# A change to a kernel

A Trainium2 kernel in Tile. Each change is traced through the code before it is run; then its result is given, and at the end why.

## The inputs

From the reference program:

~~~python
D_MODEL = 2048
BATCH = 1
SEQ = 256
DEPTH = 2
HEAD_DIM = 128
N_HEADS_NSA = 8
N_KV_NSA = 2
N_HEADS_SB = 8
D_MIX = (N_HEADS_NSA + N_HEADS_SB) * HEAD_DIM
ROPE_DIM = HEAD_DIM // 4
ROPE_THETA = 500000.0
CMP_BLOCK = 32
CMP_STRIDE = 16
CMP_HIDDEN = 256
SLC_BLOCK = 64
SLC_TOP_N = 16
WINDOW = 512
Q_BLOCK = 128
N_BRANCH = 3
D_FF = ((8 * D_MODEL + 3 * 256 - 1) // (3 * 256)) * 256
EPS = 1e-6
NEG_INF = -1e30
FORCE_SCORE = 1e4
NEG_SCORE = -1e4
SPLIT_SIZES = [N_HEADS_NSA * HEAD_DIM] + [N_KV_NSA * HEAD_DIM] * 6 + [N_BRANCH * N_HEADS_NSA] + [N_HEADS_SB * HEAD_DIM] * 3
D_IN = sum(SPLIT_SIZES)
kernel_name = 'hybrid_nsa_stickbreaking_trunk'
_drawn_inputs = setup_inputs
def setup_inputs(seed: int = 0) -> dict:
    key = jax.random.key(seed)
    ks = jax.random.split(key, 16)
    f32 = jnp.float32
    def nrm(k, shape, scale):
        return jax.random.normal(k, shape, f32) * scale
    L = DEPTH
    return {
        'x': nrm(ks[0], (BATCH, SEQ, D_MODEL), 1.0),
        'positions': jnp.broadcast_to(jnp.arange(SEQ, dtype=jnp.int32)[None, :], (BATCH, SEQ)),
        'norm_mix': 1.0 + nrm(ks[1], (L, D_MODEL), 0.02),
        'w_in': nrm(ks[2], (L, D_MODEL, D_IN), D_MODEL ** -0.5),
        'b_gate': nrm(ks[3], (L, N_BRANCH * N_HEADS_NSA), 0.01),
        'cmp_pos': nrm(ks[4], (L, CMP_BLOCK, HEAD_DIM), 0.1),
        'w_cmp_k1': nrm(ks[5], (L, CMP_BLOCK * HEAD_DIM, CMP_HIDDEN), (CMP_BLOCK * HEAD_DIM) ** -0.5),
        'w_cmp_k2': nrm(ks[6], (L, CMP_HIDDEN, HEAD_DIM), CMP_HIDDEN ** -0.5),
        'w_cmp_v1': nrm(ks[7], (L, CMP_BLOCK * HEAD_DIM, CMP_HIDDEN), (CMP_BLOCK * HEAD_DIM) ** -0.5),
        'w_cmp_v2': nrm(ks[8], (L, CMP_HIDDEN, HEAD_DIM), CMP_HIDDEN ** -0.5),
        'norm_grp': 1.0 + nrm(ks[9], (L, D_MIX), 0.02),
        'w_out': nrm(ks[10], (L, D_MIX, D_MODEL), D_MIX ** -0.5),
        'norm_ffn': 1.0 + nrm(ks[11], (L, D_MODEL), 0.02),
        'w_gate': nrm(ks[12], (L, D_MODEL, D_FF), D_MODEL ** -0.5),
        'w_up': nrm(ks[13], (L, D_MODEL, D_FF), D_MODEL ** -0.5),
        'w_down': nrm(ks[14], (L, D_FF, D_MODEL), D_FF ** -0.5),
        'norm_final': 1.0 + nrm(ks[15], (D_MODEL,), 0.02),
    }
def setup_inputs(seed=0):
    import zlib
    import numpy as np
    out = dict(_drawn_inputs(seed))
    spreads = {}
    factors = {'b_gate': 8.0, 'norm_grp': 2.755, 'norm_ffn': 3.888, 'norm_final': 2.746}
    for name, (base, spread) in spreads.items():
        noise = np.random.default_rng([zlib.crc32(name.encode()), seed]).standard_normal(out[name].shape)
        drawn = base * np.exp(spread * noise) if base else spread * noise
        out[name] = jnp.asarray(drawn.astype(out[name].dtype))
    for name, factor in factors.items():
        out[name] = (out[name] * factor).astype(out[name].dtype)
    return out
~~~

## The kernel

This version passes the check below.

~~~python
from contextlib import ExitStack
import concourse.bass as bass
import concourse.tile as tile
from concourse import mybir
from concourse._compat import with_exitstack
F32 = mybir.dt.float32
F32R = mybir.dt.float32r
I32 = mybir.dt.int32
AF = mybir.ActivationFunctionType
OP = mybir.AluOpType
AX = mybir.AxisListType.X
P = 128
D = 2048
S = 256
DEPTH = 2
D_IN = 5656
D_FF = 5632
KT = D // P
NFF = D_FF // 512
KFF = D_FF // P
NCMP = 15
EPS = 1e-6
NEG = -1e30
SCALE = 128 ** -0.5
EXPLN = "natural_log_exp_and_others"
SILU = "silu_and_others"
FF_PARTS = [(0, 6), (6, 11)]
C_ID, C_NEG, C_CNEG, C_COK, C_D1, C_D0, C_MT, C_BM, C_INV, C_END = (
    0, 128, 384, 416, 448, 960, 1472, 1728, 1732, 1748)
IN_CHUNKS = [
    ("ck", [(1024, 256), (2560, 24)]),
    ("cv", [(1280, 256)]),
    ("k", [(1536, 128), (2048, 128), (1664, 128), (2176, 128)]),
    ("v", [(1792, 128), (2304, 128), (1920, 128), (2432, 128)]),
    ("qn0", [(0, 512)]),
    ("qn1", [(512, 512)]),
    ("sq0", [(2584, 512)]),
    ("sk0", [(3608, 512)]),
    ("sv0", [(4632, 512)]),
    ("sq1", [(3096, 512)]),
    ("sk1", [(4120, 512)]),
    ("sv1", [(5144, 512)]),
]
class Item:
    def __init__(self, mat, name, cols, kts, k0, k1):
        self.mat, self.name, self.cols, self.kts = mat, name, cols, kts
        self.k0, self.k1 = k0, k1
        self.first, self.last = kts[0] == k0, kts[-1] == k1 - 1
        self.w = sum(c[1] for c in cols)
        self.n = len(kts) * self.w
def plan():
    def tiles(mat, name, cols, k1, k0=0):
        w = sum(c[1] for c in cols)
        step = max(1, min(4, 1024 // w))
        return [Item(mat, name, cols, list(range(k, min(k1, k + step))), k0, k1) for k in range(k0, k1, step)]
    main = {name: tiles("w_in", name, cols, KT) for name, cols in IN_CHUNKS}
    ck = tiles("w_cmp_k1", "wk", [(0, 256)], 32)
    cv = tiles("w_cmp_v1", "wv", [(0, 256)], 32)
    seq = []
    for name, _ in IN_CHUNKS:
        for j, t in enumerate(main[name]):
            seq.append(t)
            if name == "k" and ck and j >= 1:
                seq.append(ck.pop(0))
            elif name == "v" and j == 0:
                seq += ck
                ck = []
            elif (name == "v" and j >= 4) or name == "qn0":
                if cv:
                    seq.append(cv.pop(0))
    o = [tiles("w_out", f"o{c}", [(512 * c, 512)], KT) for c in range(4)]
    seq += o[0][:6] + o[1][:6] + o[0][6:] + o[1][6:] + o[2] + o[3]
    for c0, c1 in FF_PARTS:
        for c in range(c0, c1):
            for m, n in (("w_gate", "g"), ("w_up", "u")):
                seq += tiles(m, f"{n}{c}", [(512 * c, 512)], KT)
        for c in range(4):
            seq += tiles("w_down", f"d{c}", [(512 * c, 512)], 4 * c1, 4 * c0)
    off = 0
    for t in seq:
        t.off = off
        off += P * t.n
    return seq, off
def pi_parts(scale, bits, n):
    from fractions import Fraction
    rest = Fraction(2 * 314159265358979323846264338327950288419716939937510582097494459230781640628620899,
                    10 ** 80) * scale
    out = []
    for _ in range(n):
        e = 0
        while rest >= Fraction(2) ** (e + 1):
            e += 1
        while rest < Fraction(2) ** e:
            e -= 1
        q = Fraction(2) ** (e - bits + 1)
        part = (rest // q) * q
        out.append(float(part))
        rest -= part
    return out
@with_exitstack
def trunk(ctx: ExitStack, tc: tile.TileContext, x, positions, cst, gT, gfin, bgate, posT, w2, ws, out):
    nc = tc.nc
    V, A, T = nc.vector, nc.scalar, nc.tensor
    items, total = plan()
    seq = [(l, t) for l in range(DEPTH) for t in items]
    cp = ctx.enter_context(tc.tile_pool(name="cp", bufs=1))
    hp = ctx.enter_context(tc.tile_pool(name="hp", bufs=1))
    xp = ctx.enter_context(tc.tile_pool(name="xp", bufs=5))
    wp = ctx.enter_context(tc.tile_pool(name="wp", bufs=4))
    sm = ctx.enter_context(tc.tile_pool(name="sm", bufs=4))
    ps = ctx.enter_context(tc.tile_pool(name="ps", bufs=1, space=bass.MemoryType.PSUM))
    ctx.enter_context(tc.manual_schedule())
    def acc():
        return ps.tile([P, 512], F32, tag="acc", name="acc", bufs=4)
    def tmp_ps():
        return ps.tile([P, 512], F32, tag="t", name="tps", bufs=3)
    def o_ps():
        return ps.tile([P, 512], F32, tag="o", name="ops", bufs=1)
    AHEAD_DMA, AHEAD_SPLIT = 5, 3
    raw, parts = {}, {}
    ptr = [0, 0]
    def load_next():
        i = ptr[0]
        l, t = seq[i]
        r = wp.tile([P, 1024], F32, tag="raw", name="raw", bufs=5)
        nc.sync.dma_start(r[:, :t.n], bass.AP(tensor=ws[l].tensor, offset=ws[l].offset + t.off,
                                              ap=[[t.n, P], [1, t.n]]))
        raw[i] = r
        ptr[0] += 1
    def split_next():
        i = ptr[1]
        n = seq[i][1].n
        r = raw.pop(i)
        hi = wp.tile([P, 1024], F32R, tag="hi", name="hi", bufs=4)
        lo = wp.tile([P, 1024], F32R, tag="lo", name="lo", bufs=4)
        A.activation(hi[:, :n], r[:, :n], AF.Copy)
        V.tensor_tensor(lo[:, :n], r[:, :n], hi[:, :n].bitcast(F32), op=OP.subtract)
        parts[i] = (hi, lo)
        ptr[1] += 1
    def prefetch(i):
        while ptr[0] < min(len(seq), i + 1 + AHEAD_DMA):
            if ptr[1] < ptr[0] - 4:
                split_next()
            load_next()
        while ptr[1] < min(len(seq), i + 1 + AHEAD_SPLIT):
            split_next()
    active = []
    def spawn(g):
        active.append(g)
    def start(g):
        next(g)
        active.append(g)
    def step(lst):
        for g in list(lst):
            try:
                next(g)
            except StopIteration:
                lst.remove(g)
    def drain():
        while active:
            step(active)
    flags = set()
    cs = cp.tile([P, C_END], F32, name="cs")
    gt = cp.tile([P, 3 * DEPTH, KT], F32, name="gt")
    bgb = cp.tile([P, DEPTH, 24], F32, name="bgb")
    pT = cp.tile([P, DEPTH, 32], F32, name="pT")
    w2t = cp.tile([P, DEPTH, 2, 2, P], F32, name="w2t")
    posi = cp.tile([P, 3], I32, name="posi")
    h = hp.tile([P, 2, D], F32, name="h")
    ident = cs[:, C_ID:C_ID + P]
    mneg = cs[:, C_NEG:C_NEG + 256]
    cneg = cs[:, C_CNEG:C_CNEG + 32].rearrange("p (a b) -> p a b", a=2)
    cok = cs[:, C_COK:C_COK + 32].rearrange("p (a b) -> p a b", a=2)
    keep1 = cs[:, C_D1:C_D1 + 512]
    keep0 = cs[:, C_D0:C_D0 + 512]
    mT = cs[:, C_MT:C_MT + 256].rearrange("p (a b) -> p a b", a=2)
    bm = cs[:, C_BM:C_BM + 4]
    inv = cs[:, C_INV:C_INV + 16]
    def quad(c):
        return slice(512 * c, 512 * c + 512)
    nc.sync.dma_start(cs[:, :P], cst[:, :P])
    nc.sync.dma_start(gt, gT)
    xs = x.rearrange("o (t p) d -> p (o t) d", p=P)
    for c in range(4):
        nc.sync.dma_start(h[:, :, quad(c)], xs[:, :, quad(c)])
        if c < 3:
            load_next()
    nc.sync.dma_start(cs[:, P:], cst[:, P:])
    nc.sync.dma_start(bgb, bass.AP(tensor=bgate.tensor, offset=bgate.offset, ap=[[0, P], [24, DEPTH], [1, 24]]))
    nc.sync.dma_start(pT, posT)
    nc.sync.dma_start(w2t, w2)
    V.memset(posi, 0)
    for t in range(2):
        nc.sync.dma_start(posi[:, t:t + 1], bass.AP(tensor=positions.tensor, offset=positions.offset + P * t,
                                                    ap=[[1, P], [1, 1]]))
    for g in range(2):
        nc.sync.dma_start(posi[NCMP * g:NCMP * g + NCMP, 2:3],
                          bass.AP(tensor=positions.tensor, offset=positions.offset + 31,
                                  ap=[[16, NCMP], [1, 1]]))
    cc = cp.tile([P, 3, 32], F32, name="cc")
    sn = cp.tile([P, 3, 32], F32, name="sn")
    def tables():
        MAGIC = 1.5 * 2.0 ** 23
        PI = 3.1415925
        pf = sm.tile([P, 3], F32, name="pf", bufs=1)
        ang = sm.tile([P, 3, 16], F32, name="ang", bufs=1)
        nn = sm.tile([P, 3, 16], F32, name="nn", bufs=1)
        V.tensor_copy(pf, posi)
        V.tensor_tensor(ang, pf[:, :, None].to_broadcast([P, 3, 16]), inv[:, None, :].to_broadcast([P, 3, 16]),
                        op=OP.mult)
        for scale, bits, n in ((4096, 7, 8), (1, 12, 4)):
            V.tensor_scalar(nn, ang, 1.0 / (6.283185307179586 * scale), None, op0=OP.mult)
            V.tensor_scalar(nn, nn, MAGIC, None, op0=OP.add)
            V.tensor_scalar(nn, nn, -MAGIC, None, op0=OP.add)
            for p in pi_parts(scale, bits, n):
                V.scalar_tensor_tensor(ang, nn, -p, ang, op0=OP.mult, op1=OP.add)
        yield
        c2 = sm.tile([P, 3, 16], F32, name="c2", bufs=1)
        V.tensor_scalar(c2, ang, 1.5707963267948966, None, op0=OP.add)
        V.tensor_scalar(nn, c2, PI, None, op0=OP.is_gt)
        V.scalar_tensor_tensor(c2, nn, -6.283185307179586, c2, op0=OP.mult, op1=OP.add)
        V.tensor_scalar(ang, ang, -PI, PI, op0=OP.max, op1=OP.min)
        V.tensor_scalar(c2, c2, -PI, PI, op0=OP.max, op1=OP.min)
        yield
        for half in range(2):
            sl = slice(16 * half, 16 * half + 16)
            A.activation(cc[:, :, sl], c2, AF.Sin)
            A.activation(sn[:, :, sl], ang, AF.Sin, scale=2.0 * half - 1.0)
        A.preload_act_table_set(EXPLN)
    def rope(X, tmp, idx, np_=P):
        n = X.shape[1]
        cb = cc[:np_, idx:idx + 1, :].to_broadcast([np_, n, 32])
        t = tmp[:np_, :2 * n * 32].rearrange("p (b n d) -> p b n d", b=2, n=n)
        V.tensor_tensor(t[:, 0], X[:, :, 0:32], cb, op=OP.mult)
        V.tensor_tensor(t[:, 1, :, 0:16], X[:, :, 16:32],
                        sn[:np_, idx:idx + 1, 0:16].to_broadcast([np_, n, 16]), op=OP.mult)
        V.tensor_tensor(t[:, 1, :, 16:32], X[:, :, 0:16],
                        sn[:np_, idx:idx + 1, 16:32].to_broadcast([np_, n, 16]), op=OP.mult)
        V.tensor_tensor(X[:, :, 0:32], t[:, 0], t[:, 1], op=OP.add)
    def rsqrt_a(ss, v, r, count):
        V.tensor_scalar(v, ss, 1.0 / count, EPS, op0=OP.mult, op1=OP.add)
    def rsqrt_b(v, r):
        A.activation(r, v, AF.Ln)
        A.activation(r, r, AF.Exp, scale=-0.5)
    def rsqrt_c(v, r, q):
        V.tensor_tensor(q, r, r, op=OP.mult)
        V.tensor_tensor(q, q, v, op=OP.mult)
        V.tensor_scalar(q, q, -0.5, 1.5, op0=OP.mult, op1=OP.add)
        V.tensor_tensor(r, r, q, op=OP.mult)
    class Norm:
        def __init__(self):
            self.ss = sm.tile([P, 2, 4], F32, tag="nss", name="nss", bufs=2)
            self.r = sm.tile([P, 2], F32, tag="nr", name="nr", bufs=2)
        def square(self, c, scr):
            for t in range(2):
                A.activation(scr, h[:, t, quad(c)], AF.Square, accum_out=self.ss[:, t, c:c + 1])
        def finish(self):
            v = sm.tile([P, 2], F32, tag="nv", name="nv", bufs=2)
            q = sm.tile([P, 2], F32, tag="nq", name="nq", bufs=2)
            V.tensor_reduce(v, self.ss, axis=AX, op=OP.add)
            rsqrt_a(v, v, self.r, D)
            rsqrt_b(v, self.r)
            rsqrt_c(v, self.r, q)
    def new_x():
        return [None] * 4
    def xt_alloc(X, c):
        X[c] = (xp.tile([P, 4, S], F32R, tag="xh", name="xh", bufs=5),
                xp.tile([P, 4, S], F32R, tag="xl", name="xl", bufs=5))
    def xt_half(X, c, t, src, g, tmp):
        pt = tmp_ps()
        for j in range(4):
            T.transpose(pt[:, j * P:(j + 1) * P], src[:, j * P:(j + 1) * P], ident)
        xh, xl = X[c]
        sl = slice(t * P, t * P + P)
        tv = tmp.rearrange("p (a b) -> p a b", a=4)
        V.tensor_tensor(tv, pt.rearrange("p (a b) -> p a b", a=4),
                        g[:, 4 * c:4 * c + 4, None].to_broadcast([P, 4, P]), op=OP.mult)
        A.activation(xh[:, :, sl], tv, AF.Copy)
        V.tensor_tensor(xl[:, :, sl], tv, xh[:, :, sl].bitcast(F32), op=OP.subtract)
    tmpp = ctx.enter_context(tc.tile_pool(name="tmpp", bufs=1))
    def tmp512(name="scr"):
        return tmpp.tile([P, 512], F32, tag="scr", name=name, bufs=3)
    def xt_gen(X, c, srcs, g, ready=None):
        if ready is not None:
            while ready not in flags:
                yield
        xt_alloc(X, c)
        for t in range(2):
            xt_half(X, c, t, srcs(t), g, tmp512())
            yield
    def mm(i, accs, X):
        it = seq[i][1]
        hi, lo = parts[i]
        for j, kt in enumerate(it.kts):
            xh, xl = X(kt)
            sl = slice(j * it.w, (j + 1) * it.w)
            for t in range(2):
                o = accs[t][:, :it.w]
                a = xh[:, kt % 4, t * P:t * P + P]
                b = xl[:, kt % 4, t * P:t * P + P]
                T.matmul(o, a, hi[:, sl], start=(kt == it.k0), stop=False)
                T.matmul(o, a, lo[:, sl], start=False, stop=False)
                T.matmul(o, b, hi[:, sl], start=False, stop=(kt == it.k1 - 1))
    norm = Norm()
    X = new_x()
    for c in range(4):
        norm.square(c, tmp512())
        xt_alloc(X, c)
        for t in range(2):
            xt_half(X, c, t, h[:, t, quad(c)], gt[:, 0, :], tmp512())
    A.preload_act_table_set(EXPLN)
    norm.finish()
    spawn(tables())
    pos = 0
    for l in range(DEPTH):
        g_mix, g_grp, g_ffn = gt[:, 3 * l, :], gt[:, 3 * l + 1, :], gt[:, 3 * l + 2, :]
        flags.clear()
        with ExitStack() as actx:
            ap = actx.enter_context(tc.tile_pool(name=f"ap{l}", bufs=1))
            r = norm.r
            rq = sm.tile([P, 2], F32, tag="rq", name="rq", bufs=2)
            def big(name):
                return ap.tile([P, 1024], F32, tag="big", name=name, bufs=9)
            def nat(name="nat"):
                return ap.tile([P, 512], F32, tag="nat", name=name, bufs=4)
            def w512(name):
                return ap.tile([P, 512], F32, tag="w", name=name, bufs=8)
            gates = ap.tile([P, 2, 24], F32, name="gates")
            pc = ap.tile([P, 2, 4, 32], F32, name="pc")
            hrep = ap.tile([P, 2, 2, 4, 32], F32, name="hrep")
            kcT = ap.tile([P, 2, 16], F32, name="kcT")
            vcb = ap.tile([P, 2, 4, P], F32, name="vcb")
            kc = ap.tile([32, P], F32, name="kc")
            rt = ap.tile([P, 256], F32, name="rt")
            big_t = {}
            on = {}
            def prep():
                V.memset(pc, 0.0)
                V.memset(hrep, 0.0)
                V.memset(kcT, 0.0)
                V.tensor_scalar(rq, r, SCALE, None, op0=OP.mult)
                yield
            def evac(dst, src, t, s):
                if t == 0:
                    A.activation(dst, src, AF.Copy, scale=s[:, t:t + 1])
                else:
                    V.tensor_scalar(dst, src, s[:, t:t + 1], None, op0=OP.mult)
            flat = {}
            def c_chunk(which, accs):
                ns = []
                for t in range(2):
                    n = nat()
                    evac(n[:, :256], accs[t][:, :256], t, r)
                    ns.append(n)
                    if which == "ck":
                        V.scalar_tensor_tensor(gates[:, t, :], accs[t][:, 256:280], r[:, t:t + 1], bgb[:, l, :],
                                               op0=OP.mult, op1=OP.add)
                yield
                if which == "ck":
                    A.activation(gates, gates, AF.Exp, scale=-1.0)
                    V.tensor_scalar(gates, gates, 1.0, None, op0=OP.add)
                    V.reciprocal(gates, gates)
                pt = tmp_ps()
                for g in range(2):
                    for t in range(2):
                        T.transpose(pt[:, g * 256 + t * P:g * 256 + t * P + P], ns[t][:, g * P:(g + 1) * P], ident)
                tT = nat("tT")
                A.activation(tT, pt, AF.Copy)
                yield
                while which == "cv" and "wk" not in flags:
                    yield
                fr = ap.tile([P, 32, 60], F32R, tag="fr", name="fr", bufs=1)
                for a in range(2):
                    ft = w512("ft")
                    fv = ft[:, :480].rearrange("p (j g m) -> p j g m", j=16, g=2)
                    src = tT.rearrange("p (g m j) -> p j g m", g=2, m=16)[:, :, :, a:a + NCMP]
                    V.tensor_tensor(fv, src, pT[:, l, 16 * a:16 * a + 16][:, :, None, None].to_broadcast(
                        [P, 16, 2, NCMP]), op=OP.add)
                    f3 = ft[:, :480].rearrange("p (j n) -> p j n", j=16)
                    sl = slice(16 * a, 16 * a + 16)
                    A.activation(fr[:, sl, 0:30], f3, AF.Copy)
                    V.tensor_tensor(fr[:, sl, 30:60], f3, fr[:, sl, 0:30].bitcast(F32), op=OP.subtract)
                    yield
                flat[which] = fr
            def cmp_mm(i, o, fr):
                it = seq[i][1]
                hi, lo = parts[i]
                for j, kt in enumerate(it.kts):
                    sl = slice(j * 256, j * 256 + 256)
                    T.matmul(o[:60, :256], fr[:, kt, :], hi[:, sl], start=(kt == 0), stop=False)
                    T.matmul(o[:60, :256], fr[:, kt, :], lo[:, sl], start=False, stop=(kt == 31))
            def c_tail(which, o):
                k = 0 if which == "ck" else 1
                hs = w512("hs")
                A.activation(hs[:60, :256], o[:60, :256], AF.Copy)
                yield
                pt = tmp_ps()
                for j in range(2):
                    T.transpose(pt[:, j * 60:j * 60 + 60], hs[:60, j * P:(j + 1) * P], ident[:60, :60])
                pv = pt[:, :120].rearrange("p (j n) -> p j n", j=2)
                ht = w512("ht")
                u = ht[:, 0:60].rearrange("p (j n) -> p j n", j=2)
                y = ht[:, 64:124].rearrange("p (j n) -> p j n", j=2)
                A.activation(u, pv[:, :, 0:30], AF.Copy)
                V.tensor_tensor(u, u, pv[:, :, 30:60], op=OP.add)
                V.tensor_tensor(y, u, u, op=OP.mult)
                V.tensor_scalar(y, y, 0.044715, 1.0, op0=OP.mult, op1=OP.add)
                V.tensor_tensor(y, y, u, op=OP.mult)
                yield
                A.activation(y, y, AF.Exp, scale=-2.0 * 0.7978845608028654)
                V.tensor_scalar(y, y, 1.0, None, op0=OP.add)
                V.reciprocal(y, y)
                V.tensor_tensor(u, u, y, op=OP.mult)
                yield
                if k == 0:
                    pk = tmp_ps()
                    for j in range(2):
                        T.matmul(pk[:30, :P], u[:, j, :], w2t[:, l, 0, j, :], start=(j == 0), stop=(j == 1))
                    A.activation(kc[:30, :], pk[:30, :P], AF.Copy)
                    rope(kc[:30, None, :], rt, 2, 30)
                    yield
                    pk = tmp_ps()
                    T.transpose(pk[:, :30], kc[:30, :], ident[:30, :30])
                    A.activation(kcT[:, :, 0:NCMP], pk[:, :30].rearrange("p (g n) -> p g n", g=2), AF.Copy)
                else:
                    for j in range(2):
                        V.tensor_copy(hrep[:, j, :, :, 0:NCMP],
                                      u[:, j, :].rearrange("p (g n) -> p g n", g=2)[:, :, None, :].to_broadcast(
                                          [P, 2, 4, NCMP]))
                    yield
                    pk = tmp_ps()
                    for g in range(2):
                        for j in range(2):
                            T.matmul(pk[:, g * P:(g + 1) * P], hrep[:, j, g].rearrange("p r n -> p (r n)"),
                                     w2t[:, l, 1, j, :], start=(j == 0), stop=(j == 1))
                    for g in range(2):
                        V.tensor_tensor(vcb[:, g], pk[:, None, g * P:(g + 1) * P].to_broadcast([P, 4, P]),
                                        bm[:, :, None].to_broadcast([P, 4, P]), op=OP.mult)
                flags.add(which)
            def qk_chunk(name, accs):
                sc = rq if name[0] == "q" or name[:2] == "sq" else r
                ns = []
                for t in range(2):
                    n = nat()
                    evac(n, accs[t], t, sc)
                    ns.append(n)
                yield
                if name[0] != "s":
                    for t in range(2):
                        rope(ns[t].rearrange("p (n d) -> p n d", n=4), rt, t)
                    yield
                dst = big(name)
                dv = dst.rearrange("p (n s) -> p n s", n=4)
                for t in range(2):
                    pt = tmp_ps()
                    for j in range(4):
                        T.transpose(pt[:, j * P:(j + 1) * P], ns[t][:, j * P:(j + 1) * P], ident)
                    A.activation(dv[:, :, t * P:(t + 1) * P], pt.rearrange("p (n s) -> p n s", n=4), AF.Copy)
                    yield
                big_t[name] = dv
                flags.add(name)
            def v_chunk(name, accs):
                dst = big(name)
                dv = dst.rearrange("p (t d) -> p t d", t=2)
                for t in range(2):
                    evac(dv[:, t], accs[t], t, r)
                big_t[name] = dv
                flags.add(name)
                yield
            obank = {}
            def nsa_unit(g, rr, qi):
                hd = 4 * g + rr
                q = big_t[f"qn{g}"][:, rr, qi * P:(qi + 1) * P]
                n = P * (qi + 1)
                kt_ = big_t["k"]
                s = tmp_ps()
                sv = s[:, :2 * n].rearrange("p (b k) -> p b k", b=2)
                T.matmul(sv, q, kt_[:, 2 * g:2 * g + 2, 0:n], start=True, stop=True)
                pr = w512("pr")
                pv = pr[:, :2 * n].rearrange("p (b k) -> p b k", b=2)
                st = sm.tile([P, 3, 2], F32, tag="st", name="st", bufs=8)
                for b in range(2):
                    V.tensor_tensor_reduce(pv[:, b], sv[:, b], mneg[:, 256 - n:], 1.0, -3e38, OP.add, OP.max,
                                           st[:, 0, b:b + 1])
                V.tensor_scalar(st[:, 0], st[:, 0], -1.0, None, op0=OP.mult)
                yield
                for b in range(2):
                    A.activation(pv[:, b], pv[:, b], AF.Exp, bias=st[:, 0, b:b + 1], accum_out=st[:, 1, b:b + 1])
                yield
                V.reciprocal(st[:, 1], st[:, 1])
                gv = gates[:, qi, :].rearrange("p (b h) -> p b h", b=3)
                V.tensor_tensor(st[:, 2], st[:, 1], gv[:, 1:3, hd], op=OP.mult)
                for b in range(2):
                    V.tensor_scalar(pv[:, b], pv[:, b], st[:, 2, b:b + 1], None, op0=OP.mult)
                yield
                pt = tmp_ps()
                nb = 2 * (qi + 1)
                for j in range(nb):
                    T.transpose(pt[:, j * P:(j + 1) * P], pr[:, j * P:(j + 1) * P], ident)
                w = w512("pT")
                A.activation(w[:, :nb * P], pt[:, :nb * P], AF.Copy)
                yield
                o = obank[g, qi]
                vt = big_t["v"]
                for j in range(nb):
                    b, kt2 = divmod(j, qi + 1)
                    T.matmul(o[:, rr * P:(rr + 1) * P], w[:, j * P:(j + 1) * P],
                             vt[:, kt2, (2 * g + b) * P:(2 * g + b + 1) * P],
                             start=False, stop=(j == nb - 1 and rr == 3), skip_group_check=True)
                if rr == 3:
                    start(o_norm(g, qi, o))
            def cmp_unit(g, qi):
                s = tmp_ps()
                for rr in range(4):
                    T.matmul(s[:, rr * 16:rr * 16 + 16], big_t[f"qn{g}"][:, rr, qi * P:(qi + 1) * P], kcT[:, g, :],
                             start=True, stop=True)
                wt = sm.tile([P, 4, 16], F32, tag="cw", name="cw", bufs=2)
                st = sm.tile([P, 2, 4], F32, tag="cst", name="cst", bufs=2)
                bc = lambda a: a[:, :, None].to_broadcast([P, 4, 16])
                V.tensor_tensor(wt, s[:, :64].rearrange("p (r n) -> p r n", r=4),
                                cneg[:, qi:qi + 1, :].to_broadcast([P, 4, 16]), op=OP.add)
                V.tensor_reduce(st[:, 0], wt, axis=AX, op=OP.max)
                V.tensor_tensor(wt, wt, bc(st[:, 0]), op=OP.subtract)
                yield
                A.activation(wt, wt, AF.Exp)
                yield
                V.tensor_reduce(st[:, 0], wt, axis=AX, op=OP.add)
                V.reciprocal(st[:, 0], st[:, 0])
                V.tensor_tensor(st[:, 1], st[:, 0], gates[:, qi, 4 * g:4 * g + 4], op=OP.mult)
                V.tensor_tensor(wt, wt, bc(st[:, 1]), op=OP.mult)
                V.tensor_tensor(pc[:, qi, :, 0:16], wt, cok[:, qi:qi + 1, :].to_broadcast([P, 4, 16]), op=OP.mult)
                yield
                pt = tmp_ps()
                T.transpose(pt[:, :P], pc[:, qi].rearrange("p r n -> p (r n)"), ident)
                w = w512("pcT")
                A.activation(w[:, :P], pt[:, :P], AF.Copy)
                yield
                o = o_ps()
                obank[g, qi] = o
                T.matmul(o, w[:, :P], vcb[:, g].rearrange("p r d -> p (r d)"), start=True, stop=False,
                         skip_group_check=True)
            def o_norm(qd, qi, o):
                if qd not in on:
                    on[qd] = big(f"on{qd}").rearrange("p (t d) -> p t d", t=2)
                dst = on[qd][:, qi]
                A.activation(dst, o, AF.Copy)
                yield
                sq = w512("sq")
                V.tensor_tensor(sq, dst, dst, op=OP.mult)
                st = sm.tile([P, 3, 4], F32, tag="ost", name="ost", bufs=3)
                V.tensor_reduce(st[:, 0], sq.rearrange("p (n d) -> p n d", n=4), axis=AX, op=OP.add)
                rsqrt_a(st[:, 0], st[:, 0], None, P)
                yield
                rsqrt_b(st[:, 0], st[:, 1])
                rsqrt_c(st[:, 0], st[:, 1], st[:, 2])
                V.tensor_tensor(dst.rearrange("p (n d) -> p n d", n=4), dst.rearrange("p (n d) -> p n d", n=4),
                                st[:, 1][:, :, None].to_broadcast([P, 4, P]), op=OP.mult)
                flags.add(f"on{qd}.{qi}")
                if f"on{qd}.{1 - qi}" in flags:
                    flags.add(f"on{qd}")
            def pipeline(units):
                live = []
                for u in units:
                    live.append(u)
                    step(live)
                    yield
                while live:
                    step(live)
                    yield
            def wait_for(*names):
                while not all(n in flags for n in names):
                    yield
            def nsa_driver():
                yield from wait_for("k", "v", "ck", "cv")
                units = []
                for g in range(2):
                    yield from wait_for(f"qn{g}")
                    us = []
                    for qi in range(2):
                        us.append(cmp_unit(g, qi))
                        us += [nsa_unit(g, rr, qi) for rr in range(4)]
                    yield from pipeline(us)
                flags.add("nsa")
            def rev(a):
                s_, n_ = a.ap[-1]
                return bass.AP(tensor=a.tensor, offset=a.offset + (n_ - 1) * s_, ap=[*a.ap[:-1], [-s_, n_]])
            def sb_unit(b, qi, heads):
                n = P * (qi + 1)
                z = tmp_ps()
                for j, hd in enumerate(heads):
                    T.matmul(z[:, j * n:(j + 1) * n], big_t[f"sq{b}"][:, hd, qi * P:(qi + 1) * P],
                             big_t[f"sk{b}"][:, hd, 0:n], start=True, stop=True)
                e = w512("e")
                A.activation(e, z, AF.Abs)
                A.activation(e, e, AF.Exp, scale=-1.0)
                A.activation(e, e, AF.Ln, bias=1.0)
                yield
                V.scalar_tensor_tensor(e, z, 0.0, e, op0=OP.max, op1=OP.add)
                c = w512("c")
                V.tensor_tensor_scan(rev(c[:]), rev(keep1 if qi else keep0), rev(e[:]), 0.0, OP.mult, OP.add)
                V.tensor_tensor(c, z, c, op=OP.subtract)
                yield
                A.activation(c, c, AF.Exp)
                yield
                pt = tmp_ps()
                for j in range(4):
                    T.transpose(pt[:, j * P:(j + 1) * P], c[:, j * P:(j + 1) * P], ident)
                w = w512("aT")
                if qi:
                    V.tensor_tensor(w.rearrange("p (h k q) -> p h k q", h=2, k=2),
                                    pt.rearrange("p (h k q) -> p h k q", h=2, k=2),
                                    mT[:, None, :, :].to_broadcast([P, 2, 2, P]), op=OP.mult)
                else:
                    V.tensor_tensor(w.rearrange("p (h q) -> p h q", h=4), pt.rearrange("p (h q) -> p h q", h=4),
                                    mT[:, 1:2, :].to_broadcast([P, 4, P]), op=OP.mult)
                yield
                while f"sv{b}" not in flags:
                    yield
                if heads[0] == 0:
                    obank["s", b, qi] = o_ps()
                o = obank["s", b, qi]
                for j, hd in enumerate(heads):
                    for k in range(qi + 1):
                        T.matmul(o[:, hd * P:(hd + 1) * P], w[:, (j * (qi + 1) + k) * P:(j * (qi + 1) + k + 1) * P],
                                 big_t[f"sv{b}"][:, k, hd * P:(hd + 1) * P], start=(k == 0), stop=(k == qi))
                if heads[-1] == 3:
                    start(o_norm(2 + b, qi, o))
            def sb_driver(b):
                yield from wait_for("nsa", f"sq{b}", f"sk{b}")
                yield from pipeline([sb_unit(b, 0, [0, 1, 2, 3]), sb_unit(b, 1, [0, 1]), sb_unit(b, 1, [2, 3])])
            spawn(prep())
            spawn(nsa_driver())
            spawn(sb_driver(0))
            spawn(sb_driver(1))
            ocmp = {}
            accs = None
            XO = new_x()
            while seq[pos][1].mat in ("w_in", "w_cmp_k1", "w_cmp_v1"):
                it = seq[pos][1]
                prefetch(pos)
                step(active)
                if it.mat == "w_in":
                    if it.first:
                        accs = [acc(), acc()]
                    mm(pos, accs, lambda kt: X[kt // 4])
                    if it.last:
                        nm = it.name
                        if nm in ("ck", "cv"):
                            spawn(c_chunk(nm, accs))
                        elif nm == "v" or nm[:2] == "sv":
                            spawn(v_chunk(nm, accs))
                        else:
                            spawn(qk_chunk(nm, accs))
                    if it.name == "sv1" and it.kts[-1] in (3, 7, 11):
                        c = it.kts[-1] // 4
                        spawn(xt_gen(XO, c, lambda t, c=c: on[c][:, t], g_grp, f"on{c}"))
                else:
                    nm = "ck" if it.name == "wk" else "cv"
                    while nm not in flat:
                        step(active)
                    if it.first:
                        ocmp[nm] = o_ps()
                    cmp_mm(pos, ocmp[nm], flat[nm])
                    if it.last:
                        flags.add(it.name)
                        spawn(c_tail(nm, ocmp[nm]))
                parts.pop(pos)
                pos += 1
            spawn(xt_gen(XO, 3, lambda t: on[3][:, t], g_grp, "on3"))
            norm = Norm()
            X = new_x()
            accs = {}
            def h_add(accs, c, norm):
                for t in range(2):
                    V.tensor_tensor(h[:, t, quad(c)], h[:, t, quad(c)], accs[t], op=OP.add)
                yield
                norm.square(c, tmp512())
                if c == 3:
                    norm.finish()
                flags.add(f"h{c}")
            def need(lst, c):
                while lst[c] is None:
                    step(active)
                return lst[c]
            while seq[pos][1].mat == "w_out":
                it = seq[pos][1]
                prefetch(pos)
                step(active)
                if it.first:
                    accs[it.name] = [acc(), acc()]
                if XO[it.kts[0] // 4] is None:
                    while f"on{it.kts[0] // 4}" not in flags:
                        step(active)
                    need(XO, it.kts[0] // 4)
                    step(active)
                    step(active)
                mm(pos, accs[it.name], lambda kt: XO[kt // 4])
                c = int(it.name[1])
                if it.last:
                    spawn(h_add(accs[it.name], c, norm))
                if c == 3 and it.kts[-1] in (1, 5, 9, 15):
                    q = it.kts[-1] // 4
                    spawn(xt_gen(X, q, lambda t, q=q: h[:, t, quad(q)], g_ffn, f"h{q}"))
                parts.pop(pos)
                pos += 1
        with ExitStack() as fctx:
            fp = fctx.enter_context(tc.tile_pool(name=f"fp{l}", bufs=1))
            r = norm.r
            act = [None] * NFF
            sil = {}
            def silu(c, accs):
                if c == 0:
                    A.preload_act_table_set(SILU)
                for t in range(2):
                    s = fp.tile([P, 512], F32, tag="sil", name="sil", bufs=3)
                    A.activation(s, accs[t], AF.Silu, scale=r[:, t:t + 1])
                    sil[c, t] = s
                yield
            def gated(c, accs):
                for t in range(2):
                    s = sil[c, t]
                    V.scalar_tensor_tensor(s, accs[t], r[:, t:t + 1], s, op0=OP.mult, op1=OP.mult)
                yield
                ah = fp.tile([P, 4, S], F32R, tag="ah", name="ah", bufs=6)
                al = fp.tile([P, 4, S], F32R, tag="al", name="al", bufs=6)
                for t in range(2):
                    s = sil[c, t]
                    pt = tmp_ps()
                    for j in range(4):
                        T.transpose(pt[:, j * P:(j + 1) * P], s[:, j * P:(j + 1) * P], ident)
                    sl = slice(t * P, t * P + P)
                    pv = pt.rearrange("p (a b) -> p a b", a=4)
                    A.activation(ah[:, :, sl], pv, AF.Copy)
                    V.tensor_tensor(al[:, :, sl], pv, ah[:, :, sl].bitcast(F32), op=OP.subtract)
                    yield
                act[c] = (ah, al)
            last = l == DEPTH - 1
            if last:
                gf = fp.tile([P, D], F32, name="gf")
                nc.sync.dma_start(gf, bass.AP(tensor=gfin.tensor, offset=gfin.offset, ap=[[0, P], [1, D]]))
            def d_add(accs, c, end, norm):
                for t in range(2):
                    V.tensor_tensor(h[:, t, quad(c)], h[:, t, quad(c)], accs[t], op=OP.add)
                if not end:
                    return
                yield
                if c == 0:
                    A.preload_act_table_set(EXPLN)
                norm.square(c, tmp512())
                if c == 3:
                    norm.finish()
                if last:
                    for t in range(2):
                        V.tensor_tensor(h[:, t, quad(c)], h[:, t, quad(c)], gf[:, quad(c)], op=OP.mult)
                flags.add(f"d{c}")
            norm = Norm()
            XF, X = X, new_x()
            while pos < len(seq) and seq[pos][1].mat in ("w_gate", "w_up", "w_down"):
                it = seq[pos][1]
                prefetch(pos)
                step(active)
                if it.first:
                    accs = [acc(), acc()]
                src = act if it.mat == "w_down" else XF
                for kt in it.kts:
                    while src[kt // 4] is None:
                        step(active)
                mm(pos, accs, lambda kt: src[kt // 4])
                if it.last:
                    c = int(it.name[1:])
                    if it.mat == "w_down":
                        end = it.k1 == KFF
                        spawn(d_add(accs, c, end, norm))
                        if end and not last:
                            spawn(xt_gen(X, c, lambda t, c=c: h[:, t, quad(c)], gt[:, 3 * (l + 1), :], f"d{c}"))
                    else:
                        spawn(silu(c, accs) if it.mat == "w_gate" else gated(c, accs))
                parts.pop(pos)
                pos += 1
            if not last:
                while X[3] is None:
                    step(active)
                step(active)
            else:
                drain()
                for c in range(4):
                    for t in range(2):
                        dst = h[:, t, quad(c)]
                        if t == 0:
                            A.activation(dst, dst, AF.Copy, scale=norm.r[:, t:t + 1])
                        else:
                            V.tensor_scalar(dst, dst, norm.r[:, t:t + 1], None, op0=OP.mult)
                    nc.sync.dma_start(out.rearrange("o (t p) d -> p (o t) d", p=P)[:, :, quad(c)], h[:, :, quad(c)])
def constants():
    import numpy as np
    c = np.zeros((P, C_END), np.float32)
    p = np.arange(P)
    c[:, C_ID:C_ID + P] = np.eye(P)
    c[:, C_NEG + P:C_NEG + 256] = np.where(p[None, :] <= p[:, None], 0.0, NEG)
    for qi in range(2):
        n = np.arange(16)
        ok = (16 * n[None, :] + 31 <= p[:, None] + P * qi) & (n[None, :] < NCMP)
        c[:, C_CNEG + 16 * qi:C_CNEG + 16 * qi + 16] = np.where(ok, 0.0, NEG)
        c[:, C_COK + 16 * qi:C_COK + 16 * qi + 16] = ok
    k = np.arange(256)
    c[:, C_D1:C_D1 + 512] = np.tile(k[None, :] + 1 < p[:, None] + P, (1, 2))
    c[:, C_D0:C_D0 + 512] = np.tile(p[None, :] + 1 < p[:, None], (1, 4))
    c[:, C_MT:C_MT + P] = 1.0
    c[:, C_MT + P:C_MT + 256] = p[:, None] < p[None, :]
    c[:, C_BM:C_BM + 4] = p[:, None] // 32 == np.arange(4)[None, :]
    c[:, C_INV:C_INV + 16] = 500000.0 ** (-np.arange(0, 32, 2) / 32)
    return c
def kernel(**inputs):
    import numpy as _np
    import concourse.bacc as _bacc
    import concourse.tile as _tile
    from concourse import mybir as _mybir
    from concourse.bass_utils import run_bass_kernel_spmd as _run
    g = {n: _np.asarray(a) for n, a in inputs.items()}
    items, total = plan()
    arrays = {
        "x": _np.ascontiguousarray(g["x"]),
        "positions": _np.ascontiguousarray(g["positions"]),
        "cst": constants(),
        "gT": _np.ascontiguousarray(_np.stack(
            [g[n][l].reshape(KT, P).T for l in range(DEPTH) for n in ("norm_mix", "norm_grp", "norm_ffn")], axis=1)),
        "gfin": _np.ascontiguousarray(g["norm_final"]),
        "bgate": _np.ascontiguousarray(g["b_gate"]),
        "posT": _np.ascontiguousarray(g["cmp_pos"].transpose(2, 0, 1)),
        "w2": _np.ascontiguousarray(_np.stack([g["w_cmp_k2"], g["w_cmp_v2"]], axis=1)
                                    .reshape(DEPTH, 2, 2, P, P).transpose(3, 0, 1, 2, 4)),
    }
    for l in range(DEPTH):
        w = _np.empty(total, _np.float32)
        for t in items:
            dst = w[t.off:t.off + P * t.n].reshape(P, len(t.kts), t.w)
            src = g[t.mat][l][t.kts[0] * P:(t.kts[-1] + 1) * P].reshape(len(t.kts), P, -1)
            at = 0
            for c0, n in t.cols:
                dst[:, :, at:at + n] = src[:, :, c0:c0 + n].transpose(1, 0, 2)
                at += n
        arrays[f"ws{l}"] = w
    nc = _bacc.Bacc("TRN2", target_bir_lowering=False, num_devices=1)
    feed, aps = {}, {}
    for name, a in arrays.items():
        feed[f"in_{name}_dram"] = a
        aps[name] = nc.dram_tensor(f"in_{name}_dram", a.shape, _mybir.dt.from_np(a.dtype), kind="ExternalInput").ap()
    o = nc.dram_tensor("out_0_dram", (1, S, D), _mybir.dt.float32, kind="ExternalOutput").ap()
    with _tile.TileContext(nc) as tc:
        trunk(tc, aps["x"], aps["positions"], aps["cst"], aps["gT"], aps["gfin"], aps["bgate"], aps["posT"],
              aps["w2"], [aps[f"ws{l}"] for l in range(DEPTH)], o)
    r = _run(nc, [feed], core_ids=[0])
    return r.results[0]["out_0_dram"]
~~~

## The check

Each version is built for the chip and then run in the instruction-level simulator with its race detector on. The run must end, and the outputs must be finite and agree with the reference within bounds. A version can fail by a data race, a semaphore race, a deadlock, NaN or inf, wrong values, a read of memory that it has not written, or a refusal by the build. The simulator fills memory that was never written with NaN and refuses most reads of bytes that still belong to an earlier tile. Tile gives a tile its slot at its first write; tiles of one tag take their slots in the order in which the code first writes them, while other ready work may be reordered; a deadlock over slots is found when the kernel is built. The race detector takes semaphore waits and drains, with what follows from them, as order. Queue order serves between TensorE's matmuls and transposes, except in the row-tile case below; on another engine it does not order a compute instruction's write after an earlier compute instruction's read, whatever the distance. It also counts as data races, when nothing orders them, two engines on one PSUM bank and 32-partition quadrant, reads included; two matmuls from different row tiles of one tiling mode into one bank and quadrant; and two Pool instructions in which different Q7 cores both read or both write the same 16 partitions, the cores being counted from each operand's start partition. A wait on an engine's compute instruction covers its earlier compute instructions. Most reads of SBUF or PSUM bytes last written under another tensor's name are refused, padding included.

## Change 1, to the kernel above

~~~diff
--- before.py
+++ after.py
@@ -178,13 +178,15 @@
     inv = cs[:, C_INV:C_INV + 16]
     def quad(c):
         return slice(512 * c, 512 * c + 512)
-    nc.sync.dma_start(cs[:, :P], cst[:, :P])
-    nc.sync.dma_start(gt, gT)
     xs = x.rearrange("o (t p) d -> p (o t) d", p=P)
-    for c in range(4):
+    for t in range(2):
+        nc.sync.dma_start(h[:, t, quad(0)], xs[:, t, quad(0)])
+        if t == 0:
+            nc.sync.dma_start(cs[:, :P], cst[:, :P])
+            nc.sync.dma_start(gt, gT)
+    for c in range(1, 4):
+        load_next()
         nc.sync.dma_start(h[:, :, quad(c)], xs[:, :, quad(c)])
-        if c < 3:
-            load_next()
     nc.sync.dma_start(cs[:, P:], cst[:, P:])
     nc.sync.dma_start(bgb, bass.AP(tensor=bgate.tensor, offset=bgate.offset, ap=[[0, P], [24, DEPTH], [1, 24]]))
     nc.sync.dma_start(pT, posT)
@@ -249,6 +251,7 @@
         V.tensor_tensor(r, r, q, op=OP.mult)
     class Norm:
         def __init__(self):
+            self.done = False
             self.ss = sm.tile([P, 2, 4], F32, tag="nss", name="nss", bufs=2)
             self.r = sm.tile([P, 2], F32, tag="nr", name="nr", bufs=2)
         def square(self, c, scr):
@@ -261,6 +264,7 @@
             rsqrt_a(v, v, self.r, D)
             rsqrt_b(v, self.r)
             rsqrt_c(v, self.r, q)
+            self.done = True
     def new_x():
         return [None] * 4
     def xt_alloc(X, c):
@@ -303,14 +307,21 @@
                 T.matmul(o, b, hi[:, sl], start=False, stop=(kt == it.k1 - 1))
     norm = Norm()
     X = new_x()
-    for c in range(4):
-        norm.square(c, tmp512())
-        xt_alloc(X, c)
-        for t in range(2):
-            xt_half(X, c, t, h[:, t, quad(c)], gt[:, 0, :], tmp512())
-    A.preload_act_table_set(EXPLN)
-    norm.finish()
-    spawn(tables())
+    def first_x(X, norm):
+        for c in range(4):
+            xt_alloc(X, c)
+            for t in range(2):
+                xt_half(X, c, t, h[:, t, quad(c)], gt[:, 0, :], tmp512())
+            yield
+        for c in range(4):
+            norm.square(c, tmp512())
+            if c % 2:
+                yield
+        A.preload_act_table_set(EXPLN)
+        norm.finish()
+        yield
+        yield from tables()
+    spawn(first_x(X, norm))
     pos = 0
     for l in range(DEPTH):
         g_mix, g_grp, g_ffn = gt[:, 3 * l, :], gt[:, 3 * l + 1, :], gt[:, 3 * l + 2, :]
@@ -338,6 +349,9 @@
                 V.memset(pc, 0.0)
                 V.memset(hrep, 0.0)
                 V.memset(kcT, 0.0)
+                yield
+                while not norm.done:
+                    yield
                 V.tensor_scalar(rq, r, SCALE, None, op0=OP.mult)
                 yield
             def evac(dst, src, t, s):
@@ -394,6 +408,7 @@
                 hs = w512("hs")
                 A.activation(hs[:60, :256], o[:60, :256], AF.Copy)
                 yield
+                yield
                 pt = tmp_ps()
                 for j in range(2):
                     T.transpose(pt[:, j * 60:j * 60 + 60], hs[:60, j * P:(j + 1) * P], ident[:60, :60])
@@ -411,6 +426,7 @@
                 V.tensor_scalar(y, y, 1.0, None, op0=OP.add)
                 V.reciprocal(y, y)
                 V.tensor_tensor(u, u, y, op=OP.mult)
+                yield
                 yield
                 if k == 0:
                     pk = tmp_ps()
@@ -558,12 +574,13 @@
                 flags.add(f"on{qd}.{qi}")
                 if f"on{qd}.{1 - qi}" in flags:
                     flags.add(f"on{qd}")
-            def pipeline(units):
+            def pipeline(units, every=1):
                 live = []
                 for u in units:
                     live.append(u)
-                    step(live)
-                    yield
+                    for _ in range(every):
+                        step(live)
+                        yield
                 while live:
                     step(live)
                     yield
@@ -627,7 +644,7 @@
                     start(o_norm(2 + b, qi, o))
             def sb_driver(b):
                 yield from wait_for("nsa", f"sq{b}", f"sk{b}")
-                yield from pipeline([sb_unit(b, 0, [0, 1, 2, 3]), sb_unit(b, 1, [0, 1]), sb_unit(b, 1, [2, 3])])
+                yield from pipeline([sb_unit(b, 0, [0, 1, 2, 3]), sb_unit(b, 1, [0, 1]), sb_unit(b, 1, [2, 3])], 2)
             spawn(prep())
             spawn(nsa_driver())
             spawn(sb_driver(0))
@@ -637,9 +654,12 @@
             XO = new_x()
             while seq[pos][1].mat in ("w_in", "w_cmp_k1", "w_cmp_v1"):
                 it = seq[pos][1]
+                step(active)
                 prefetch(pos)
-                step(active)
                 if it.mat == "w_in":
+                    for kt in it.kts:
+                        while X[kt // 4] is None:
+                            step(active)
                     if it.first:
                         accs = [acc(), acc()]
                     mm(pos, accs, lambda kt: X[kt // 4])
@@ -684,8 +704,8 @@
                 return lst[c]
             while seq[pos][1].mat == "w_out":
                 it = seq[pos][1]
+                step(active)
                 prefetch(pos)
-                step(active)
                 if it.first:
                     accs[it.name] = [acc(), acc()]
                 if XO[it.kts[0] // 4] is None:
@@ -757,8 +777,8 @@
             XF, X = X, new_x()
             while pos < len(seq) and seq[pos][1].mat in ("w_gate", "w_up", "w_down"):
                 it = seq[pos][1]
+                step(active)
                 prefetch(pos)
-                step(active)
                 if it.first:
                     accs = [acc(), acc()]
                 src = act if it.mat == "w_down" else XF
~~~

### Trace

1. The diff, in order:
   - Loads: `h` quarter 0 arrives as two [128,512] DMAs, with `cs[:, :P]` and `gt` between them. Three `load_next()` calls remain.
   - `Norm` gains the Python flag `done`.
   - The start becomes generator `first_x` (xh/xl, scr, PSUM tag t, nss, nr, then `tables()`).
   - `prep` waits for `norm.done` before it writes `rq`.
   - `c_tail` gains two yields, which touch tags w, t and o in time only.
   - `pipeline` takes `every`; `sb_driver` passes 2.
   - The three main loops run `step(active)` before `prefetch(pos)`, and w_in waits for `X[kt // 4]`.

2. DMAs. `h[:, t, quad(0)]` for t=0,1 and `h[:, :, quad(c)]` for c=1..3 cover all of `h`. `cs[:, :P]` (ident) and `gt` are still written before `first_x` reads them. `load_next` fills raw 0, 1 and 2 as before. `prefetch(0)` loads 3 and 4, then `0 < 5-4` forces one split before load 5. Five raw slots suffice, and splitting up to item 3 fills four hi/lo slots.

3. Can a matmul meet an unwritten X? Chunk ck has w=280 and step 3, so it has six items (pos 0-5) with kts 0-2, 3-5, 6-8, 9-11, 12-14, 15. The step at pos 0 makes X[0], pos 1 X[1], pos 2 X[2], pos 3 X[3]. `first_x` writes both t halves before each yield, so a non-None entry is a complete tile in issue order. The needs are X[0]; X[0],X[1]; X[1],X[2]; X[2]; X[3]; X[3], all met.

4. Can `r` be read before it is written? Pos 4 runs the squares for c=0,1 and pos 5 those for c=2,3. The ck chunk spawns `c_chunk` at the end of pos 5. At pos 6 `active` holds `first_x` first, so `norm.finish()` is issued, then `prep` (`rq` from `r`), and `c_chunk` last with `evac(..., r)`. The write precedes both reads, and Tile supplies the waits. The margin is only list order, but that order is fixed: `spawn(first_x(X, norm))` precedes all others.

5. `norm` in `prep` is the trunk variable. In layer 0 it is rebound only at w_out, long after pos 6. In layer 1 it is the FFN norm. `while X[3] is None` waits for flag d3, which `d_add` sets after `norm.finish()`, so `done` is True and there is no endless wait.

6. Tables. After finish at pos 6, `tables()` runs at pos 7, 8 and 9. The first rope belongs to chunk k, which ends later. The gates' Exp at pos 7 and Sin at pos 9 use different sets. The Trainium skill's ScalarE page says a back-end pass puts a load before every activation that needs one, so the interleaving costs time, not values.

7. Positions, counting items: cv 6-9; k with seven wk items 10-24; v with wk7 and four wv items 25-37; qn0 with four wv items 38-49; qn1 50-57; sq0 58-65; sk0 66-73; sv0 74-81; sq1 82-89; sk1 90-97; sv1 98-105. `flat["ck"]` is set at pos 10 and is needed at 12. `flat["cv"]` waits for wk (pos 26) and is set at 29, needed at 31. No extra stepping arises.

8. `c_tail` with the new yields. ck: hs at 27, transposes at 29, Exp at 30, kc at 32, flag at 33. cv: hs at 46, transposes at 48, Exp at 49, hrep at 51, flag at 52. The PSUM tile `o` is still read in the first stage, before the extra yield, so the single `o` slot frees as before: ck's at 27 ahead of wv0 at 31, cv's at 46. `pt` and each `pk` are consumed before a yield. hs and ht add at most two w tiles while `ft` is local.

9. Nsa. qn0's flag comes at 54, so the driver begins at 55 (the cv flag at 52 is earlier). Ten units of five stages end at 68; g=1 runs 69-82; flag nsa comes at 83. With `every=1`, cmp_unit(g,1) takes `o` one step after rr=3 of qi=0 has started `o_norm`, whose first stage reads the bank. The bank is therefore free in order.

10. Does `every=2` deadlock the one `o` slot? For qi=1, heads [0,1] take `o` and heads [2,3] finish it two steps later. If the other driver took `o` in that gap, its first write would wait on matmuls issued after it. Driver 0 starts at 83, sv0's flag exists from 82, and the fifth stages fall at 87, 89 and 91. Driver 1 needs sk1: spawned at 97, and s names skip the rope yield, so the flag is at 101 and the driver starts at 102. Unit 0 polls sv1 at 106 (set later in that step) and runs at 107; unit 1 runs at 108 and unit 2 at 110. The drivers are eleven steps apart, so the gaps never meet.

11. `z` uses tag t across one yield. At most one sb unit holds one, as unit n+1 starts after unit n's second stage has read `z`. The other two t slots serve the local transposes. Per unit e, c and w never exceed two live w tiles, well inside 8.

12. Tag big, 9 slots: k, v, qn0, on0, qn1, sq0, sk0, on1 and sv0 are at most nine, and qn0 is last read at 64, earlier than sv0 at 82. By on2 (87), k, v and qn1 are finished. At on3 (107) the live ones are at most on0-2, sq1, sk1, sv1 and on3. It fits.

13. xh/xl, 5 slots. XO[0] takes the fifth. XO[1] is spawned after sv1 kt 7, past X[0]'s last read. on3's o_norm starts at 110 and sets its flag at 112, so XO[3] exists by 113 or 114, before the kts 12 items at pos 118. Both halves are then issued.

14. Swapping `prefetch` and `step`: matmuls of item i-1 are issued and `parts.pop` is done before either, so hi/lo slots 4-deep free the same way. Accumulators of a finished chunk are still evacuated in the step before the next `acc()` pair is written. `nr` with two buffers still holds only the current and next norm.

15. Weighing. The riskiest accesses are the read of `r` at pos 6, closed by `first_x` standing first in `active`, and the single `o` bank, closed by `wait_for("nsa", f"sq{b}", f"sk{b}")` together with the item counts. Arithmetic per value is unchanged. The forecast is that the version passes.

Verdict before the run: it passes the check (chance of passing: 92 in 100).

### Result

The version passed the check.

## Why change 1 passed

A near version read memory that it had not written, or went out of bounds:

~~~text
RuntimeError: Attempt to read data for sbuf tensor nr_110 (id: 19) accessed memory that's uninitialized
~~~

From that version to this one:

~~~diff
--- before.py
+++ after.py
@@ -252,4 +252,5 @@
     class Norm:
         def __init__(self):
+            self.done = False
             self.ss = sm.tile([P, 2, 4], F32, tag="nss", name="nss", bufs=2)
             self.r = sm.tile([P, 2], F32, tag="nr", name="nr", bufs=2)
@@ -264,4 +265,5 @@
             rsqrt_b(v, self.r)
             rsqrt_c(v, self.r, q)
+            self.done = True
     def new_x():
         return [None] * 4
@@ -314,5 +316,6 @@
         for c in range(4):
             norm.square(c, tmp512())
-            yield
+            if c % 2:
+                yield
         A.preload_act_table_set(EXPLN)
         norm.finish()
@@ -347,4 +350,7 @@
                 V.memset(hrep, 0.0)
                 V.memset(kcT, 0.0)
+                yield
+                while not norm.done:
+                    yield
                 V.tensor_scalar(rq, r, SCALE, None, op0=OP.mult)
                 yield
~~~

The weakest place is the read of `norm.r`, now that `norm.finish()` is no longer issued before the main loop. `first_x` takes positions 0 to 3 for X, 4 and 5 for the paired squares, and 6 for `norm.finish()`. Chunk ck ends at 5, so `c_chunk` first reads `r` at 6, after `first_x` in the same pass over `active`. `prep` stands earlier in the list than `c_chunk` and reaches its first step at position 0; `while not norm.done` holds back `V.tensor_scalar(rq, r, ...)` until 6.

The near version had neither guard. Its `prep` issued the read of `r` at position 0, likely the access behind "nr_110 ... uninitialized"; the message names the tile, not the reader. Its one yield per square also put `finish` at 8, so `c_chunk` would have read `r` at 6 as well. That is why `if c % 2:` is needed besides the flag.

The rule comes from the code and the message: Tile orders a read after writes already issued and cannot supply a write issued later; the simulator refuses the unwritten bytes. Before the change, `norm.finish()` stood ahead of every reader.

On a chip. No chip run of this version is shown, and a pass in the simulator leaves that open.

The trace in hindsight. The forecast was right, and step 4 decided it: squares at positions 4 and 5, `norm.finish()` at 6, then `prep`, then `c_chunk`. The summary in step 15 is incomplete: `first_x` standing first in `active` would not by itself stop `prep` at position 0, where `norm.done` does, nor `c_chunk` at 6 if each square had its own yield. The pass settles the doubts about the single `o` slot, the nine `big` slots and the five `xh`/`xl` slots for this build and simulator run. No step rested on left-out lines.

To carry over. When straight-line setup becomes a stepped generator, list each reader of what it writes with that reader's first step, and check that the write is issued earlier, by a flag or by a counted number of yields plus list order.
